# A change to a kernel

A Trainium2 kernel in Tile for eight cores. Each change is traced through the code before it is run; then its result is given, and at the end why.

## The inputs

From the reference program:

~~~python
D_MODEL = 1024
BATCH = 1
SEQ = 256
DEPTH = 2
MEM_LEN = 256
CONV_WIDTH = 256
CONV_K = 3
RET_HEADS = 4
RET_QK_DIM = 64
RET_V_DIM = 128
RET_CHUNK = 128
RET_QK = RET_HEADS * RET_QK_DIM
RET_V = RET_HEADS * RET_V_DIM
ROPE_BASE = 10000.0
SG_GROUPS = 4
SG_GROUP_DIM = 64
SG_WIDTH = SG_GROUPS * SG_GROUP_DIM
SG_CHUNK = 128
N_BRANCH = 3
XA_HEADS = 4
XA_HEAD_DIM = D_MODEL // XA_HEADS
D_FF = -(-8 * D_MODEL // (3 * 256)) * 256
EPS = 1e-6
IN_WIDTHS = (CONV_WIDTH, CONV_WIDTH, CONV_WIDTH,
             RET_QK, RET_QK, RET_V, RET_V,
             2 * SG_WIDTH,
             N_BRANCH * D_MODEL)
IN_COLS = int(sum(IN_WIDTHS))
IN_SPLITS = [int(s) for s in np.cumsum(IN_WIDTHS)[:-1]]
kernel_name = "hybrid_conv_retention_sgu_xattn_block"
_drawn_inputs = setup_float32
def setup_float32(seed: int = 0) -> dict:
    key = jax.random.key(0)
    ks = jax.random.split(key, 32)
    L = DEPTH
    f32 = jnp.float32
    def w(k, shape, fan_in):
        return jax.random.normal(k, shape, f32) * (fan_in ** -0.5)
    def gain(k, shape):
        return 1.0 + 0.02 * jax.random.normal(k, shape, f32)
    return {
        "x": jax.random.normal(ks[0], (BATCH, SEQ, D_MODEL), f32),
        "mem": jax.random.normal(ks[1], (BATCH, MEM_LEN, D_MODEL), f32),
        "norm_mix": gain(ks[2], (L, D_MODEL)),
        "w_in": w(ks[3], (L, D_MODEL, IN_COLS), D_MODEL),
        "conv_w": 0.5 * jax.random.normal(ks[4], (L, CONV_K, CONV_WIDTH), f32),
        "w_a_out": w(ks[5], (L, CONV_WIDTH, D_MODEL), CONV_WIDTH),
        "ret_gn": gain(ks[6], (L, RET_V)),
        "w_b_out": w(ks[7], (L, RET_V, D_MODEL), RET_V),
        "sg_ln": gain(ks[8], (L, SG_WIDTH)),
        "sg_w": w(ks[9], (L, SG_GROUPS, SG_CHUNK, SG_CHUNK), SG_CHUNK),
        "sg_b": 1.0 + 0.1 * jax.random.normal(ks[10], (L, SG_GROUPS, SG_CHUNK), f32),
        "w_c_out": w(ks[11], (L, SG_WIDTH, D_MODEL), SG_WIDTH),
        "w_o": w(ks[12], (L, D_MODEL, D_MODEL), D_MODEL),
        "norm_xa": gain(ks[13], (L, D_MODEL)),
        "norm_mem": gain(ks[14], (L, D_MODEL)),
        "xa_q": w(ks[15], (L, D_MODEL, D_MODEL), D_MODEL),
        "xa_k": w(ks[16], (L, D_MODEL, D_MODEL), D_MODEL),
        "xa_v": w(ks[17], (L, D_MODEL, D_MODEL), D_MODEL),
        "xa_o": w(ks[18], (L, D_MODEL, D_MODEL), D_MODEL),
        "norm_ffn": gain(ks[19], (L, D_MODEL)),
        "w1": w(ks[20], (L, D_MODEL, D_FF), D_MODEL),
        "w3": w(ks[21], (L, D_MODEL, D_FF), D_MODEL),
        "w2": w(ks[22], (L, D_FF, D_MODEL), D_FF),
        "final_norm": gain(ks[23], (D_MODEL,)),
    }
def setup_float32(seed=0):
    import zlib
    import numpy as np
    out = dict(_drawn_inputs(seed))
    spreads = {}
    factors = {'ret_gn': 6.311,
     'sg_ln': 8.0,
     'norm_xa': 8.0,
     'norm_mem': 8.0,
     'norm_ffn': 3.065,
     'final_norm': 2.906}
    for name, (base, spread) in spreads.items():
        noise = np.random.default_rng([zlib.crc32(name.encode()), seed]).standard_normal(out[name].shape)
        drawn = base * np.exp(spread * noise) if base else spread * noise
        out[name] = __import__('jax').numpy.asarray(drawn.astype(out[name].dtype))
    for name, factor in factors.items():
        out[name] = (out[name] * factor).astype(out[name].dtype)
    return out
def setup_inputs():
    return {k: jnp.asarray(v).astype(jnp.bfloat16) for k, v in setup_float32(0).items()}
~~~

## The kernel

This version passes the check below. Parts that the changes do not touch are left out, as marked.

~~~python
import numpy as np
HOOK = {}
import concourse.bass as bass
from concourse import mybir
F32 = mybir.dt.float32
BF = mybir.dt.bfloat16
FP = mybir.dt.float16
ACT = mybir.ActivationFunctionType
ALU = mybir.AluOpType
AX = mybir.AxisListType
ET = mybir.EngineType
EPS = 1e-6
ALL = ("core_a", "core_b", "hbm")
HEAD = ("core_a", "core_b")
def input_shard_spec():
    return {
        "conv_w": (None, None, ALL),
        "w_a_out": (None, None, ALL),
        "ret_gn": (None, HEAD),
        "w_b_out": (None, None, ALL),
        "sg_ln": (None, HEAD),
        "sg_w": (None, HEAD, None, None),
# ... lines 23 to 30 left out
        "w3": (None, None, ALL),
        "w2": (None, ALL, None),
    }
def _tables():
    idx = np.arange(128, dtype=np.float64)
    dec = np.zeros((8, 128, 2, 128))
    for r in range(8):
        h, n = r // 2, r % 2
        lg = np.log(1.0 - 2.0 ** (-5.0 - h))
        d = idx[None, :] - idx[:, None]
        dec[r, :, 0] = np.where(d >= 0, np.exp(lg * np.maximum(d, 0)), 0.0) * 0.125
        if n:
            dec[r, :, 1] = np.exp(lg * (d + 128)) * 0.125
    inv = 10000.0 ** (-np.arange(32, dtype=np.float64) / 32)
    rope = np.zeros((128, 2, 3, 2, 32))
    for i, off in enumerate((0, 0, -128)):
        a = (idx + off)[:, None] * inv[None, :]
        rope[:, 0, i, 0] = rope[:, 0, i, 1] = np.cos(a)
        rope[:, 1, i, 0] = -np.sin(a)
        rope[:, 1, i, 1] = np.sin(a)
    trilT = (idx[:, None] <= idx[None, :]).astype(np.float64)
    unit = np.concatenate([np.eye(128), trilT], 1)
    flag = np.zeros((8, 128, 1))
    flag[1::2] = 1.0
    percore = np.concatenate([dec.reshape(8, 128, 256), flag], 2)
    return unit.astype(mybir.dt.np(BF)), rope.reshape(128, -1).astype(np.float32), percore.astype(np.float32)
class _Op:
    __slots__ = ("lab", "cols", "i", "eng", "run", "dur", "deps", "succ", "pri", "start", "end", "kind", "xfer", "tiles", "left", "ready", "res")
def _span(ap):
    off = ap.offset
    if not isinstance(off, int):
        return None
    row = ap.ap[0][0]
    lo = off % row if row else off
    return lo, lo + sum((n - 1) * s for s, n in ap.ap[1:]) + 1
def _cols(ap):
    n = 1
    for _, m in ap.ap[1:]:
        n *= m
    return n
class Recorder:
    HOP, RAW = 170, 70
    def __init__(self, tc, depth):
        self.tc, self.depth = tc, depth
        self.ops, self.acc, self.use, self.prev, self.seq = [], {}, {}, {}, {}
    def tile(self, pool, shape, dt, name, tag, bufs=1):
        t = pool.tile(shape, dt, name=name, tag=tag, bufs=bufs)
        nm = t[:].tensor.name
        s = self.seq.setdefault(tag, [])
        if len(s) >= bufs:
            self.prev[nm] = s[-bufs]
        s.append(nm)
        return t
    def add(self, eng, run, outs, ins, dur, kind="c", xfer=0):
        o = _Op()
        o.lab = ",".join(a.tensor.name for a in outs)
        o.i, o.eng, o.run, o.dur, o.kind, o.xfer = len(self.ops), eng, run, dur, kind, xfer
        o.deps, o.succ = {}, []
        for ap, w in [(a, True) for a in outs] + [(a, False) for a in ins]:
            ap, hint = ap if isinstance(ap, tuple) else (ap, None)
            t = ap.tensor
            if ap.space.name == "DRAM":
                continue
            nm = t.name
            used = self.use.setdefault(nm, set())
            if nm in self.prev:
                for p in self.use.get(self.prev[nm], ()):
                    o.deps.setdefault(p, 0)
            if ap.space.name == "PSUM":
                l = self.acc.get(nm)
                if l is not None and l != o.i:
                    o.deps[l] = max(o.deps.get(l, 0), 0 if self.ops[l].eng == eng else 1)
                self.acc[nm] = o.i
            else:
                sp = hint or _span(ap)
                for (j, sp2, w2) in self.acc.get(nm, ()):
                    if j != o.i and (w or w2) and (sp is None or sp2 is None or (sp[0] < sp2[1] and sp2[0] < sp[1])):
                        o.deps[j] = max(o.deps.get(j, 0), 1 if w2 else 0)
                self.acc.setdefault(nm, []).append((o.i, sp, w))
            used.add(o.i)
        o.deps.pop(o.i, None)
        self.ops.append(o)
        return o
    def lat(self, a, b, raw):
        if a.kind == "load":
            return 950
        if a.kind == "exch":
            return 450 if raw else 0
        if a.eng == b.eng:
            return self.RAW if raw and a.eng != "PE" else 0
        return self.HOP
    def schedule(self):
        ops = self.ops
        for o in ops:
            o.left = len(o.deps)
            o.ready = 0
            for d in o.deps:
                ops[d].succ.append(o)
        for o in reversed(ops):
            o.pri = max([self.lat(o, s, s.deps[o.i]) + s.pri for s in o.succ], default=0) + o.dur
            if o.kind == "load":
                o.pri += o.xfer + 1400
            elif o.kind == "exch":
                o.pri += o.xfer + 500
        free, avail, fifo, loads = {}, {}, 0, []
        for o in ops:
            avail.setdefault(o.eng, [])
            free[o.eng] = 0
            if not o.left:
                avail[o.eng].append(o)
        done = 0
        while done < len(ops):
            best = None
            for e, av in avail.items():
                if not av:
                    continue
                f = free[e]
                if e == "SP" and len(loads) >= self.depth:
                    f = max(f, loads[-self.depth].end)
                m = min(max(f, o.ready) for o in av)
                c = max((o for o in av if max(f, o.ready) <= m + 100), key=lambda o: (o.pri, -o.i))
                st = max(f, c.ready)
                if best is None or st < best[0]:
                    best = (st, c)
            st, o = best
            avail[o.eng].remove(o)
            o.start = st
            free[o.eng] = st + o.dur
            o.end = st + o.dur
            if o.kind == "load":
                fifo = max(fifo, st + 1400) + o.xfer
                o.end = fifo
                loads.append(o)
            elif o.kind == "exch":
                fifo = max(fifo, st + 500) + o.xfer
                o.end = fifo
            done += 1
            for s in o.succ:
                s.ready = max(s.ready, o.end + self.lat(o, s, s.deps[o.i]))
                s.left -= 1
                if not s.left:
                    avail[s.eng].append(s)
        return sorted(ops, key=lambda o: (o.start, o.i))
class Eng:
    def __init__(self, rec, real, key):
        self._r, self._e, self._k = rec, real, key
    def __getattr__(self, name):
        fn, rec, key = getattr(self._e, name), self._r, self._k
        def call(*a, **k):
            hints, a = a, [x[0] if isinstance(x, tuple) else x for x in a]
            aps = [x for x in a if hasattr(x, "tensor")]
            outs = [v for n, v in k.items() if n in ("out", "accum_out") and v is not None]
            ins = [v for n, v in k.items() if n not in ("out", "accum_out") and hasattr(v, "tensor")]
            if "out" not in k:
                outs.append(aps[0])
                aps = aps[1:]
            ins += aps
            c = _cost(key, name, outs, ins, a, k)
            known = {id(x[0]): x for x in hints if isinstance(x, tuple)}
            o = rec.add(key, lambda: fn(*a, **k), outs, [known.get(id(x), x) for x in ins], c)
            mv = ins[-1] if name == "matmul" else ins[0] if ins else None
            o.cols = _cols(outs[-1]) * ((4 if name == "matmul" else 2) if key == "PE" and mv.dtype == F32 else 1)
            o.lab += ":" + name
            return o
        return call
def _cost(key, name, outs, ins, a, k):
    n = _cols(outs[-1])
    wide = any(x.dtype == F32 or x.space.name == "PSUM" for x in outs + ins if _cols(x) > 1)
    if key == "PE":
        mv = ins[-1] if name == "matmul" else ins[0]
        c = max(n, 64) * 0.47 + 4
        return c * (4 if name == "matmul" and mv.dtype == F32 else 2 if mv.dtype == F32 else 1)
    if key == "ACT":
        c = 55 + 0.83 * _cols(ins[0])
        return c + 93 * sum(hasattr(k.get(x), "tensor") for x in ("scale", "bias", "accum_out"))
    if key == "DVE":
        if name in ("memset",):
            return 100 + 0.5 * n
        if name in ("bn_stats", "reduce_max"):
            return 65 + 1.05 * _cols(ins[0])
        if name in ("tensor_scalar", "tensor_copy"):
            return 68 + n * (0.52 if ins[0].space.name == "PSUM" or wide else 0.3) + 60 * (n > 8)
        return 68 + (1.04 if wide else 0.52) * n
    if k.get("op") == ALU.pow or ALU.pow in a:
        return 346 + 160 * n
    return 140 + 2.1 * n
def kernel(tc, ins, outs):
    nc = tc.nc
    rec = Recorder(tc, 4)
    V, S, G, PE = (Eng(rec, x, y) for x, y in ((nc.vector, "DVE"), (nc.scalar, "ACT"), (nc.gpsimd, "POOL"), (nc.tensor, "PE")))
    Q = nc.sync
    unit_np, rope_np, percore_np = _tables()
    utab = nc.inline_tensor(unit_np, name="utab")
    rtab = nc.inline_tensor(rope_np, name="rtab")
    ptab = nc.inline_tensor(percore_np, name="ptab")
    GROUPS = [list(range(8))]
    SYNC = mybir.DependencyInfo(mybir.DependencyClass.Sync, mybir.DependencyReason.DATA)
    from contextlib import ExitStack
    with ExitStack() as es:
        wp = es.enter_context(tc.sbuf_pool(name="wp", bufs=1))
        xp = es.enter_context(tc.sbuf_pool(name="xp", bufs=1))
        tp = es.enter_context(tc.sbuf_pool(name="tp", bufs=1))
        cp = es.enter_context(tc.psum_pool(name="cp", bufs=1))
        def T(shape, dt, name, tag=None, bufs=1):
            return rec.tile(tp, shape, dt, name, tag or name, bufs)
        def W(shape, dt, name, tag=None):
            return rec.tile(wp, shape, dt, name, tag or name)
        cnt = [0]
        def BK(i, dt=F32):
            cnt[0] += 1
            return rec.tile(cp, [128, 512 if dt == F32 else 1024], dt, f"k{i}_{cnt[0]}", f"b{i}")
        keys = []
        ex = {}
        def exbuf(nm, ap, layers=(0, 1)):
            for l in layers:
                ex[nm, l] = ap
                keys.append((nm, l))
        cvr = xp.tile([128, 2, 256], FP, name="cvr")
        sgr = xp.tile([64, 8, 128], FP, name="sgr")
        rtr = xp.tile([128, 8, 2, 128], FP, name="rtr")
        mgr = xp.tile([128, 2, 8, 2, 128], FP, name="mgr")
        vtr = [xp.tile([128, 8, 256], FP, name=f"vtr{i}") for i in range(2)]
        ptr = xp.tile([128, 8, 2, 128], FP, name="ptr")
        X2, X3, X4, FFR = (xp.tile([128, 2, 8, 128], FP, name=nm) for nm in ("X2", "X3", "X4", "FFR"))
        shared = [cvr, sgr, rtr, mgr, vtr[0], vtr[1], ptr, X2, X3, X4, FFR]
        exbuf("cv", cvr[:])
        exbuf("sg", sgr[:])
        exbuf("rt", rtr[:], (0,))
        exbuf("rt", rtr[:, :, 0:1], (1,))
        exbuf("vt", vtr[0][:], (0,))
        exbuf("vt", vtr[1][:], (1,))
        exbuf("pt", ptr[:])
        for c in range(2):
            exbuf(f"mg{c}", mgr[:, c], (0,))
            exbuf(f"mg{c}", mgr[:, c, :, 0:1], (1,))
            exbuf(f"x2{c}", X2[:, c])
            exbuf(f"x3{c}", X3[:, c])
            exbuf(f"ff{c}", FFR[:, c])
            exbuf(f"x4{c}", X4[:, c])
        pid_s = Q.partition_id()
        pid_v = nc.vector.partition_id()
        pid_p = nc.tensor.partition_id()
        pid_a = nc.scalar.partition_id()
        na = pid_a & 1
        nv = pid_v & 1
        jv = pid_v & 6
        np_ = pid_p & 1
        h2 = pid_s & 6
        dmas = []
        def D(out, in_, lim=True):
            run = min(out.ap[-1][1], in_.ap[-1][1]) * 2
            if len(out.ap) == 3 and out.ap[1][0] == out.ap[2][1] and in_.ap[1][0] == in_.ap[2][1]:
                run *= out.ap[1][1]
            size = out.ap[0][1] * _cols(out) * (4 if out.dtype == F32 else 2)
            def go():
                i = Q.dma_start(out=out, in_=in_)
                if len(dmas) >= rec.depth:
                    tc.add_manual_dep(i.ins, dmas[-rec.depth].ins.name, SYNC, reason="bounded number of loads in flight")
                dmas.append(i)
                return i
            rec.add("SP", go, [out], [], 60, "load", size / (330 if run >= 512 else 180 if run >= 128 else 146) + 20)
        x_in = ins["x"][0].rearrange("(c p) d -> p c d", p=128)
        mem_in = ins["mem"][0].rearrange("(c p) d -> p c d", p=128)
        xn = W([128, 2, 1024], BF, "xn")
        uni = W([128, 256], BF, "uni")
        gvec = W([56, 128], BF, "gvec")
        gsrc = [ins[nm].rearrange("l (k p) -> (l k) p", p=128) for nm in ("norm_mix", "norm_xa", "norm_ffn")]
        gsrc.append(ins["final_norm"].rearrange("(k p) -> k p", p=128))
        for i in range(2):
            D(gvec[i * 16:(i + 1) * 16, :], gsrc[i])
        D(xn[:, 0], x_in[:, 0], False)
        D(uni[:], utab[:, :], False)
        D(xn[:, 1], x_in[:, 1], False)
        for i in range(2, 4):
            D(gvec[i * 16:i * 16 + gsrc[i].shape[0], :], gsrc[i], False)
        wA, wZ, wC, wG = {}, {}, {}, {}
        wa, wb, wc, wo_, wk, wq, wv, xo, w1, w3, w2 = ({} for _ in range(11))
        cvd, gnt, lnt, sgw, sgb = ({} for _ in range(5))
        def w_in(l):
            return ins["w_in"][l].rearrange("(k p) c -> p k c", p=128)
        def load_A(l):
            w = w_in(l)
            A = wA[l] = W([128, 8, 256], BF, f"wA{l}", "wA")
            for a in range(2):
                ks = slice(a * 4, a * 4 + 4)
                D(A[:, ks, 0:64], w[:, ks, bass.ds(768 + h2 * 32, 64)], l)
                D(A[:, ks, 64:128], w[:, ks, bass.ds(1024 + h2 * 32, 64)], l)
                D(A[:, ks, 128:256], w[:, ks, bass.ds(1280 + h2 * 64, 128)], l)
        def load_Z(l):
            w = w_in(l)
            Z = wZ[l] = W([128, 8, 448], BF, f"wZ{l}", "wZ")
            for a in range(2):
                ks = slice(a * 4, a * 4 + 4)
                D(Z[:, ks, 0:64], w[:, ks, bass.ds(2304 + h2 * 32, 64)], l)
                D(Z[:, ks, 64:320], w[:, ks, 2560:2816], l)
                D(Z[:, ks, 320:448], w[:, ks, bass.ds(1792 + h2 * 64, 128)], l)
        def load_C(l):
            w = w_in(l)
            C = wC[l] = W([128, 8, 96], BF, f"wC{l}", "wC")
            for i in range(3):
                D(C[:, :, i * 32:(i + 1) * 32], w[:, :, bass.ds(i * 256 + pid_s * 32, 32)])
        def load_gates(l):
            w = w_in(l)
            t = wG[l] = W([128, 8, 3, 128], BF, f"wG{l}", "wG")
            for i in range(3):
                for a in range(2):
                    ks = slice(a * 4, a * 4 + 4)
                    D(t[:, ks, i], w[:, ks, bass.ds(2816 + i * 1024 + pid_s * 128, 128)])
        small_raw = {}
        def load_small(l):
            r = small_raw[l] = {}
            for nm, shape, src in (("cvw", [32, 3], ins["conv_w"][l].rearrange("k c -> c k")),
# ... lines 343 to 346 left out
                r[nm] = W(shape, BF, f"{nm}r{l}")
                D(r[nm][:], src, False)
            lnt[l] = r["ln"]
        def ld(dct, l, name, shape, src, parts=1):
            t = dct[l] = W(shape, BF, f"{name}{l}", name)
            m = shape[1] // parts
            for a in range(parts):
                D(t[:, a * m:(a + 1) * m], src[:, a * m:(a + 1) * m])
        def load_outs(l):
            t = wa[l] = W([128, 2, 128], BF, f"wa{l}", "wa")
            src = ins["w_a_out"][l].rearrange("(r t p) c -> t r p c", r=8, t=2, p=16)
            for i in range(2):
                D(t[:, i], src[i])
            ld(wc, l, "wc", [64, 4, 128], ins["w_c_out"][l].rearrange("(k p) c -> p k c", p=64))
            ld(wb, l, "wb", [128, 4, 128], ins["w_b_out"][l].rearrange("(k p) c -> p k c", p=128))
        def load_wo(l):
            ld(wo_, l, "wo_", [128, 8, 128], ins["w_o"][l].rearrange("(k p) c -> p k c", p=128), 2)
        def load_wk(l):
            ld(wk, l, "wk", [128, 8, 256], ins["xa_k"][l].rearrange("(p k) c -> p k c", k=8), 2)
        def load_wq(l):
            ld(wq, l, "wq", [128, 8, 256], ins["xa_q"][l].rearrange("(k p) c -> p k c", p=128), 2)
        def load_wv(l):
            ld(wv, l, "wv", [128, 8, 128], ins["xa_v"][l].rearrange("(p k) c -> p k c", k=8))
        def load_xo(l):
            ld(xo, l, "xo", [128, 8, 128], ins["xa_o"][l].rearrange("(k p) c -> p k c", p=128), 2)
        def load_ffn(l):
            ld(w1, l, "w1", [128, 8, 352], ins["w1"][l].rearrange("(k p) c -> p k c", p=128), 4)
            ld(w3, l, "w3", [128, 8, 352], ins["w3"][l].rearrange("(k p) c -> p k c", p=128), 4)
            t = w2[l] = W([128, 3, 1024], BF, f"w2{l}", "w2")
            for i in range(2):
                D(t[:, i], ins["w2"][l, i * 128:i * 128 + 128])
            D(t[0:96, 2], ins["w2"][l, 256:352])
        load_A(0)
        memn = W([128, 2, 1024], BF, "memn")
        pct = W([128, 257], F32, "pct")
        rope_t = W([128, 384], F32, "rope")
        gmr = W([128, 2, 8], BF, "gmr")
        D(rope_t[:], rtab[:, :], False)
        D(gmr[:], ins["norm_mem"].rearrange("l (p k) -> p l k", k=8), False)
        D(memn[:, 0], mem_in[:, 0], False)
        D(memn[:, 1], mem_in[:, 1], False)
        D(pct[:], ptab[bass.ds(pid_s, 1)].rearrange("o p f -> (o p) f"), False)
        load_wk(0)
        load_Z(0)
        load_C(0)
        load_small(0)
        load_gates(0)
        load_outs(0)
        load_wq(0)
        xs = W([128, 2, 128], BF, "xs")
        D(xs[:], x_in[:, :, bass.ds(pid_s * 128, 128)])
        load_wv(0)
        load_wo(0)
        load_xo(0)
        load_ffn(0)
        idb = uni[:, 0:128]
        trilT = uni[:, 128:256]
        rope = rope_t[:].rearrange("p (a i f) -> p a i f", a=2, i=3)
        dec = pct[:, 0:256].rearrange("p (a c) -> p a c", a=2)
        flag = pct[:, 256:257]
        wz = W([128, 256], BF, "wz")
        G.memset(wz[:], 0.0)
        onef = W([128, 128], F32, "onef")
        oneb = W([128, 1], BF, "oneb")
        mhalf = W([128, 2], F32, "mhalf")
        zp = W([32, 258], FP, "zp")
        hdp = [W([128, 384], FP, f"hdp{c}") for c in range(2)]
        G.memset(onef[:], 1.0)
        G.memset(oneb[:], 1.0)
        G.memset(mhalf[:], -0.5)
        G.memset(zp[:], 0.0)
        for c in range(2):
            G.memset(hdp[c][:], 0.0)
        idf = W([128, 128], F32, "idf")
        idh = W([128, 128], FP, "idh")
        V.tensor_copy(idf[:], idb)
        V.tensor_copy(idh[:], idb)
        fbank = [6]
        def FB(dt=F32):
            fbank[0] = 13 - fbank[0]
            return BK(fbank[0], dt)
        def warm(n, w=256):
            if n:
                ps = FB()
                for _ in range(n):
                    PE.matmul(ps[:, 0:w], wz[:, 0:128], wz[:, 0:w], start=True, stop=True)
        psg = BK(5, BF)
        PE.transpose(psg[:, 0:56], gvec[:], idb[0:56, 0:56])
# ... lines 435 to 438 left out
        def split_gain(dst, src):
            V.tensor_scalar(dst[:, 1], src, 2097153.0, None, ALU.mult)
            V.tensor_tensor(dst[:, 0], dst[:, 1], src, ALU.subtract)
            V.tensor_tensor(dst[:, 0], dst[:, 1], dst[:, 0], ALU.subtract)
            V.tensor_tensor(dst[:, 1], src, dst[:, 0], ALU.subtract)
# ... lines 444 to 450 left out
        def gain_mul(out, in_, i, l, ks):
            n = ks.stop - ks.start
            V.tensor_tensor(out[:, ks], in_[:, ks], gb16[:, i, l, ks].unsqueeze(2).to_broadcast([128, n, 128]), ALU.mult)
        def gmix(l, k): return gT[:, l * 8 + k:l * 8 + k + 1]
        def gxa(l, k): return gT[:, 16 + l * 8 + k:16 + l * 8 + k + 1]
        def gffn(l, k): return gT[:, 32 + l * 8 + k:32 + l * 8 + k + 1]
        def gfin(k): return gT[:, 48 + k:48 + k + 1]
# ... lines 458 to 471 left out
        def rstd_of(out, src, n, scale, eps, l):
            t = T([128, 2], F32, f"rt_{out.name}", tag="rst_t", bufs=2)
            V.tensor_scalar(t[:, 0:n], src, scale, eps, ALU.mult, ALU.add)
            G.tensor_tensor(out[:, 0:n], t[:, 0:n], mhalf[:, 0:n], ALU.pow)
        with tc.collective(replica_groups=GROUPS, shared_outs=[t[:] for t in shared], sems=len(keys)) as cc:
            sem = {k: cc.sems[i] for i, k in enumerate(keys)}
            def exch(nm, l, src, pat, a2a=False, sizes=None):
                dst = ex[nm, l]
                kw = {"rearrange" if a2a else "repeat": pat, "sizes": sizes}
                def go():
                    n0 = {i.name for i in nc.all_instructions()}
                    inc = cc.remote_dma_broadcast_einops(dst, src, remote_sem=sem[nm, l], **kw)
                    new = [i.name for i in nc.all_instructions() if i.name not in n0]
                    cc.wait_inc(sem[nm, l], inc, acquire=[dst])
                    return new
                rec.add("POOL", go, [dst], [src], 60, "exch", {"cv": 364, "sg": 364, "rt": 728 * (2 - l)}.get(nm, 728 * (2 - l) if nm[:2] == "mg" else 1456 if nm in ("vt", "pt") else 728))
            mmT = {}
            tabs = {}
            def mem_sq(c):
                if c == 0:
                    tabs["mss"] = T([128, 2], F32, "mss")
                    tabs["mr"] = T([128, 2], F32, "mr")
                junk = T([128, 1024], BF, f"junkm{c}", tag="junkt")
                S.activation(junk[:], memn[:, c], ACT.Square, accum_out=tabs["mss"][:, c:c + 1])
                if c == 1:
                    rstd_of(tabs["mr"], tabs["mss"][:], 2, 1.0 / 1024, EPS, 0)
            def mem_spread():
                dm = T([128, 2, 128], F32, "dm", tag="dg")
                ps = FB()
                for c in range(2):
                    V.tensor_scalar(dm[:, c], idf[:], tabs["mr"][:, c:c + 1], None, ALU.mult)
                    PE.matmul(ps[:, c * 128:(c + 1) * 128], onef[:], dm[:, c], start=True, stop=True)
                Rm = tabs["Rm"] = W([128, 256], F32, "Rm")
                S.activation(Rm[:], ps[:, 0:256], ACT.Copy)
            def mm_gains():
                V.tensor_copy(gmT[:], gmr[:])
                split_gain(gms, gmT[:, 0])
            def mm_half(l, j):
                if j == 0:
                    mmT[l] = W([128, 2 - l, 8, 256], FP, f"mm{l}")
                ps = FB(BF)
                pv = ps[:].rearrange("p (k r) -> p k r", k=4)
                for k4 in range(4):
                    k = 4 * j + k4
                    for c in range(2):
                        PE.transpose(pv[:, k4, c * 128:(c + 1) * 128], memn[:, c].rearrange("p (d k) -> p k d", k=8)[:, k], idb)
                tabs["mm", j] = pv
            def mm_evac(l, j):
                pv = tabs["mm", j]
                for k4 in range(4):
                    k = 4 * j + k4
                    for t in range(2 - l):
                        g = gmT[:, 1, k:k + 1] if l else gms[:, t, k:k + 1]
                        if j == 1:
                            S.activation(mmT[l][:, t, k], pv[:, k4], ACT.Copy, scale=g)
                        else:
                            V.tensor_scalar(mmT[l][:, t, k], pv[:, k4], g, None, ALU.mult)
            def t_K(l, db, half):
                n = 2 - l
                if db == 0 and half == 0:
                    tabs["kt", l] = T([128, 2, n, 256], FP, f"kt{l}", tag="kt")
                if half == 0 and (l or not db):
                    tabs["kps"] = FB()
                o = 0 if l else 256 * db
                ps = tabs["kps"][:, o:o + 256]
                kt = tabs["kt", l]
                for k in range(half * 4, half * 4 + 4):
                    for t in range(n):
                        PE.matmul(ps, wk[l][:, k, db * 128:(db + 1) * 128], mmT[l][:, t, k],
                                  start=(k == 0 and t == 0), stop=(k == 7 and t == n - 1))
                if half == 1:
                    tabs["kp", l, db] = ps
# ... lines 544 to 585 left out
            def t_V(l):
                ps = FB()
                for k in range(8):
                    for t in range(2 - l):
                        PE.matmul(ps[:, 0:256], wv[l][:, k], mmT[l][:, t, k], start=(k == 0 and t == 0), stop=(k == 7 and t == 1 - l))
                vt = T([128, 256], FP, f"vt{l}", tag="vt")
                V.tensor_tensor(vt[:], ps[:, 0:256], tabs["Rm"][:], ALU.mult)
                exch("vt", l, vt[:], "R p f -> S p R f")
# ... lines 594 to 603 left out
            def queue_tabs(l):
                L = []
                if l:
                    for j in range(2):
                        L.append(lambda j=j: (mm_half(1, j), mm_evac(1, j)))
                    L.append(lambda: t_V(l))
                    for db in range(2):
                        L.append(lambda db=db: (t_K(l, db, 0), t_K(l, db, 1)))
                    for db in range(2):
                        L.append(lambda db=db: t_wqT(l, db))
                    for j in range(4):
                        L.append(lambda j=j: t_A(l, j))
                else:
                    for db in range(2):
                        L.append(lambda db=db: t_wqT(l, db))
                    L.append(lambda: t_V(l))
                    for j in range(4):
                        L.append(lambda j=j: t_A(l, j))
                for hh in range(2):
                    L.append(lambda hh=hh: t_B(l, hh))
                for f in L:
                    f()
            def sq_stat(sq, c, ps, col):
                for k in range(8):
                    PE.matmul(ps[:, col:col + 1], sq[:, c, k], oneb[:], start=(k == 0), stop=(k == 7))
            xres = None
            for l in range(2):
                n = 2 - l
                DT = F32 if l == 0 else FP
                ident = idf if l == 0 else idh
                if l == 0:
                    ss = T([128, 2], F32, "xss")
                    junk = T([128, 1024], BF, "junk2", tag="junkt")
                    for c in range(2):
                        S.activation(junk[:], xn[:, c], ACT.Square, accum_out=ss[:, c:c + 1])
                    rst = T([128, 2], F32, "rst0")
                    rstd_of(rst, ss[:], 2, 1.0 / 1024, EPS, 0)
                    Ht = [T([128, 8, 2, 128], FP, f"H{t}", tag=f"H{t}") for t in range(2)]
                    H = [h[:].rearrange("p k c r -> p c k r") for h in Ht]
                    for bank, ks in ((3, (0, 1, 2)), (4, (3, 4, 5)), (5, (6, 7))):
                        ps = BK(bank, BF)
                        pv = ps[:].rearrange("p (k c r) -> p k c r", k=4, c=2)
                        for i, k in enumerate(ks):
                            for c in range(2):
                                PE.transpose(pv[:, i, c], xn[:, c, k * 128:(k + 1) * 128], idb)
                        for i, k in enumerate(ks):
                            for t in range(2):
                                if bank == 3:
                                    S.activation(Ht[t][:, k], pv[:, i], ACT.Copy, scale=gxs[:, t, k:k + 1])
                                else:
                                    V.tensor_scalar(Ht[t][:, k], pv[:, i], gxs[:, t, k:k + 1], None, ALU.mult)
                    wAl, wZl, wCl, wGl = (w[0][:] for w in (wA, wZ, wC, wG))
                else:
                    Hg = T([128, 2, 8, 128], FP, "Hg", tag="H0")
                    H = [Hg]
                    sq = T([128, 2, 8, 128], BF, "sqm", tag="sq")
                    for c in range(2):
                        for a in range(2):
                            gain_mul(Hg[:, c], X4[:, c], 0, 1, slice(4 * a, 4 * a + 4))
                    S.activation(sq[:, 0], X4[:, 0], ACT.Square)
                    S.activation(sq[:, 1, 0:4], X4[:, 1, 0:4], ACT.Square)
                    V.tensor_tensor(sq[:, 1, 4:8], X4[:, 1, 4:8], X4[:, 1, 4:8], ALU.mult)
                    wAl, wZl, wCl, wGl = (w[1][:] for w in (wA, wZ, wC, wG))
                def own(t, k):
                    ap = H[t][:, bass.ds(np_, 1), k].rearrange("p o f -> p (o f)")
                    return ap if l else (ap, (k * 256, k * 256 + 256))
                psA = BK(0)
                psZ = BK(1)
                psAo = psA[:].rearrange("p (b f) -> p b f", b=4)[:, 0:4:3]
                def bank_a():
                    for k in ((0, 3, 1, 4, 2, 5, 6, 7) if l == 0 else range(8)):
                        for t in range(n):
                            st, sp = (k == 0 and t == 0), (k == 7 and t == n - 1)
                            PE.matmul(psA[:, 128:320], H[t][:, 0, k], wAl[:, k, 64:256], start=st, stop=sp, skip_group_check=True)
                            PE.matmul(psAo, own(t, k), wAl[:, k].rearrange("p (b f) -> p b f", b=2), start=False, stop=sp, skip_group_check=True)
                if l == 1:
                    pst = BK(3)
# ... lines 681 to 687 left out
                def f_ro():
                    V.tensor_scalar(roh[:], ro[:], 0.5, None, ALU.mult)
                    V.tensor_tensor(ro2[:, 0:1], ro[:], ro[:], ALU.mult)
                    V.tensor_tensor(ro2[:, 1:2], ro[:], roh[:], ALU.mult)
                    V.tensor_tensor(rk2[:, 0:1], rst[:, 0:1], rst[:, 0:1], ALU.mult)
                    V.tensor_scalar(dec2[:, 0], dec[:, 0], ro2[:, 0:1], None, ALU.mult)
                    V.tensor_scalar(dec2[:, 1], dec[:, 1], rk2[:, 0:1], None, ALU.mult)
                def bank_z(ks=range(8)):
                    for k in ks:
                        for t in range(n):
                            st, sp = (k == 0 and t == 0), (k == 7 and t == n - 1)
                            PE.matmul(psZ[:, 0:448], own(t, k), wZl[:, k], start=st, stop=sp)
                def f_stat():
                    if l == 1:
                        sq_stat(sq, 0, pst, 0)
                        sq_stat(sq, 1, pst, 1)
                        rstd_of(rst, pst[:, 0:2], 2, 1.0 / 1024, EPS, l)
                    V.tensor_tensor(d[:], rst[:, 1:2], rst[:, 0:1], ALU.subtract)
                    V.scalar_tensor_tensor(ro[:], d[:], flag, rst[:, 0:1], ALU.mult, ALU.add)
                R_ = {}
                def rt(nm, shape, dt):
                    R_[nm] = T(shape, dt, f"{nm}{l}", tag=nm)
                    return R_[nm]
                def f_v():
                    S.activation(rt("vO", [128, 128], DT)[:], psA[:, 384:512], ACT.Copy)
                    S.activation(rt("vP", [128, 128], DT)[:], psA[:, 192:320], ACT.Copy)
                def f_rope():
# ... lines 715 to 719 left out
                    V.tensor_tensor(t2[:, :, 32:64], qk[:, :, 0:32], rope[:, 1, :, 32:64], ALU.mult)
                    V.tensor_tensor(tr[:], t1[:], t2[:], ALU.add)
                def f_pqt():
                    pqt = R_["pqt"] = BK(3, DT)
                    for i in range(3):
                        PE.transpose(pqt[0:64, i * 128:(i + 1) * 128], R_["tr"][:, i], ident[:])
                def f_qT():
                    S.activation(rt("qT", [64, 3, 128], DT)[:], R_["pqt"][0:64, 0:384].rearrange("p (i c) -> p i c", i=3), ACT.Copy)
                def f_dg():
                    dg = rt("dg", [128, 2, 128], F32)
                    for c in range(2):
                        V.tensor_scalar(dg[:, c], idf[:], rst[:, c:c + 1], None, ALU.mult)
                def f_psR():
                    ps = R_["psR"] = BK(4)
                    for c in range(2):
                        PE.matmul(ps[:, c * 128:(c + 1) * 128], onef[:], R_["dg"][:, c], start=True, stop=True)
                def f_Rb():
                    Rb = rt("Rb", [128, 256], F32)
                    S.activation(Rb[:], R_["psR"][:, 0:256], ACT.Copy)
                    R2 = rt("R2", [32, 256], F32)
                    G.tensor_tensor(R2[:], Rb[0:32], Rb[0:32], ALU.mult)
                def f_S():
                    ps = R_["psS"] = BK(4)
                    qT = R_["qT"]
                    for i in range(2):
                        PE.matmul(ps[:, i * 128:(i + 1) * 128], qT[:, 1 + i], qT[:, 0], start=True, stop=True)
                def f_Sm():
                    V.tensor_tensor(rt("Sm", [128, 2, 128], DT)[:], R_["psS"][:, 0:256].rearrange("p (a c) -> p a c", a=2), dec2[:], ALU.mult)
                def f_O():
                    ps = R_["psO"] = BK(0)
                    PE.matmul(ps[:, 0:128], R_["Sm"][:, 0], R_["vO"][:], start=True, stop=False)
                    PE.matmul(ps[:, 0:128], R_["Sm"][:, 1], R_["vP"][:], start=False, stop=True)
                def f_ostat():
                    st6, mv, rg = rt("st6", [128, 6], F32), rt("mv", [128, 2], F32), rt("rg", [128, 2], F32)
                    V.bn_stats(st6[:], R_["psO"][:, 0:128])
                    V.bn_aggr(mv[:], st6[:])
                    rstd_of(rg, mv[:, 1:2], 1, ro2[:, 0:1], EPS, l)
                def f_c1():
                    c1 = rt("c1", [128, 1], F32)
                    V.tensor_tensor(c1[:], R_["rg"][:, 0:1], ro2[:, 1:2], ALU.mult)
                    V.tensor_scalar(rt("dgc", [128, 128], DT)[:], ident[:], c1[:], None, ALU.mult)
                def f_thg():
                    S.activation(rt("thg", [128, 128], F32)[:], psZ[:, 320:448], ACT.Tanh, scale=roh[:])
                def f_sgt():
                    V.scalar_tensor_tensor(rt("sgt", [128, 128], F32)[:], R_["thg"][:], 1.0, psZ[:, 320:448], ALU.add, ALU.mult)
                def f_r1():
                    V.scalar_tensor_tensor(rt("r1", [128, 128], DT)[:], R_["psO"][:, 0:128], R_["mv"][:, 0:1], R_["sgt"][:], ALU.subtract, ALU.mult)
                def f_prt():
                    ps = R_["prt"] = BK(3)
                    PE.matmul(ps[:, 0:128], R_["r1"][:], R_["dgc"][:], start=True, stop=True)
                def f_rtp():
                    rtp = rt("rtp", [128, n, 128], FP)
                    S.activation(rtp[:, 0], R_["prt"][:, 0:128], ACT.Copy, scale=gnt[l][:])
                    if n == 2:
                        V.scalar_tensor_tensor(rtp[:, 1], R_["prt"][:, 0:128], gnt[l][:], rtp[:, 0], ALU.mult, ALU.subtract)
                    exch("rt", l, rtp[:], "R p t f -> S p R t f")
                def f_z1():
                    zx, zs = (rt(nm, [128, 320], F32) for nm in ("zx", "zs"))
                    S.activation(zx[:], psZ[:, 0:320], ACT.Copy, scale=ro[:])
                    S.activation(zs[:], psZ[:, 0:320], ACT.Square, scale=ro[:])
                    V.scalar_tensor_tensor(zs[:], zs[:], 1.0 / 0.044715, zx[:], ALU.add, ALU.mult)
                def f_z2():
                    S.activation(R_["zs"][:], R_["zs"][:], ACT.Tanh, scale=0.7978845608028654 * 0.044715)
                def f_z3():
                    zx = R_["zx"]
                    V.scalar_tensor_tensor(zx[:], R_["zs"][:], 1.0, zx[:], ALU.add, ALU.mult)
                    z6, zmv, zr = rt("z6", [128, 6], F32), rt("zmv", [128, 2], F32), rt("zr", [128, 2], F32)
                    V.bn_stats(z6[:], zx[:, 64:320])
                    V.bn_aggr(zmv[:], z6[:])
                    rstd_of(zr, zmv[:, 1:2], 1, 1.0, 4 * EPS, l)
                def f_vh():
                    V.scalar_tensor_tensor(rt("vh", [128, 64], DT)[:], R_["zx"][:, bass.ds(64 + jv * 32, 64)], R_["zmv"][:, 0:1], lnt[l][:], ALU.subtract, ALU.mult)
                def f_wsr():
                    V.tensor_scalar(rt("wsr", [128, 128], DT)[:], sgw[l][:], R_["zr"][:, 0:1], None, ALU.mult)
                def f_psV():
                    ps = R_["psV"] = BK(4)
                    PE.matmul(ps[:, 0:64], R_["wsr"][:], R_["vh"][:], start=True, stop=True)
                def f_yc():
                    V.scalar_tensor_tensor(rt("yc", [128, 64], DT)[:], R_["psV"][:, 0:64], sgb[l][:], R_["zx"][:, 0:64], ALU.add, ALU.mult)
                def f_pyt():
                    ps = R_["pyt"] = BK(0, DT)
                    PE.transpose(ps[0:64, 0:128], R_["yc"][:], ident[:])
                def f_sgp():
                    sgp = rt("sgp", [64, 128], FP)
                    S.activation(sgp[:], R_["pyt"][0:64, 0:128], ACT.Copy, scale=0.5)
                    exch("sg", l, sgp[:], "R p f -> S p R f")
                def f_conv():
                    psC = R_["psC"] = BK(2)
                    pc = psC[0:96, 0:256].rearrange("p (c r) -> p c r", c=2)
                    for k in range(8):
                        PE.matmul(pc, wCl[:, k], H[0][:, :, k], start=(k == 0), stop=(k == 7))
                def f_cev():
                    psC = R_["psC"]
                    ac, ab = rt("ac", [32, 256], F32), rt("ab", [32, 256], F32)
                    S.activation(ac[:], psC[32:64, 0:256], ACT.Copy)
                    S.activation(ab[:], psC[64:96, 0:256], ACT.Copy)
                    G.tensor_tensor(ac[:], ac[:], R_["R2"][:], ALU.mult)
                def f_ab():
                    ab = R_["ab"]
                    G.tensor_tensor(ab[:], ab[:], R_["Rb"][0:32], ALU.mult)
                def f_zp():
                    V.tensor_tensor(zp[:, 2:258], R_["psC"][0:32, 0:256], R_["ac"][:], ALU.mult)
                def f_tap():
                    for i in range(3):
                        PE.matmul(R_["psC"][0:32, 256:512], cvd[l][:, i], zp[:, i:i + 256], start=(i == 0), stop=(i == 2))
                def f_cvp():
                    cvp = rt("cvp", [32, 256], FP)
                    V.tensor_tensor(cvp[:], R_["psC"][0:32, 256:512], R_["ab"][:], ALU.mult)
                    exch("cv", l, cvp[:], "R (t p) f -> S (R p) t f", sizes={"t": 2, "p": 16})
                gth = T([128, 3, 2, 128], F32, f"gth{l}", tag="gth")
                gb = {}
                def gate(i, hf):
                    if hf == 0:
                        gb[i] = (BK(5), 0)
                    b, o = gb[i]
                    ps = b[:, o:o + 256].rearrange("p (c r) -> p c r", c=2)
                    for k in range(hf * 4, hf * 4 + 4):
                        PE.matmul(ps, wGl[:, k, i], H[0][:, :, k], start=(k == 0), stop=(k == 7))
                def gpost(i):
                    b, o = gb[i]
                    ps = b[:, o:o + 256].rearrange("p (c r) -> p c r", c=2)
                    V.tensor_tensor(gth[:, i], ps, R_["Rb"][:].rearrange("p (c r) -> p c r", c=2), ALU.mult)
                    S.activation(gth[:, i], gth[:, i], ACT.Tanh, scale=0.5)
# ... lines 843 to 981 left out
                for k in range(8):
                    for t in range(n):
                        PE.matmul(psc[:, 0:256], X2[:, bass.ds(np_, 1), k].rearrange("p o f -> p (o f)"), At[:, t, k],
                                  start=(k == 0 and t == 0), stop=(k == 7 and t == n - 1))
                    if k == 4:
                        psa = BK(3)
# ... lines 988 to 1002 left out
                for mt in range(2):
                    PE.matmul(ppt[:, mt * 128:(mt + 1) * 128], Pm[:, mt * 128:(mt + 1) * 128], dgp[:], start=True, stop=True)
                ptp = T([128, 2, 128], FP, f"ptp{l}", tag="ptp")
                S.activation(ptp[:], ppt[:, 0:256].rearrange("p (m r) -> p m r", m=2), ACT.Copy)
# ... lines 1007 to 1012 left out
                x3h = T([128, 2, 128], FP, f"x3h{l}", tag="x3h")
                x3 = T([128, 256], F32, f"x3f{l}", tag="xres", bufs=2)
                for c in range(2):
                    cs = slice(c * 128, c * 128 + 128)
                    for h in range(4):
                        for mt in range(2):
                            PE.matmul(p3[c][:, 0:128], Bm[:, h, mt], ptr[:, 2 * h + c, mt], start=(h == 0 and mt == 0), stop=(h == 3 and mt == 1))
                    V.tensor_tensor(x3h[:, c], p3[c][:, 0:128], x2[:, cs], ALU.add)
                    exch(f"x3{c}", l, x3h[:, c], "R p f -> S p R f")
                for c in range(2):
                    cs = slice(c * 128, c * 128 + 128)
                    V.tensor_tensor(x3[:, cs], p3[c][:, 0:128], x2[:, cs], ALU.add)
                if l == 0:
                    queue_tabs(1)
# ... lines 1027 to 1033 left out
                def ffn_mid(c):
                    th = T([128, 352], F32, f"th{l}{c}", tag="th", bufs=2)
                    S.activation(th[:], pu[c][0][:, 0:352], ACT.Tanh, scale=rfh[c][:])
                    V.scalar_tensor_tensor(th[:], th[:], 1.0, pu[c][0][:, 0:352], ALU.add, ALU.mult)
                    V.scalar_tensor_tensor(hdp[c][:, 0:352], th[:], rf2[c][:], pu[c][1][:, 0:352], ALU.mult, ALU.mult)
                def ffn_T(c):
                    pt = BK(4, FP)
                    for i in range(3):
                        PE.transpose(pt[:, i * 128:(i + 1) * 128], hdp[c][:, i * 128:(i + 1) * 128], idh[:])
                    S.activation(hT[:, c], pt[:, 0:384].rearrange("p (i r) -> p i r", i=3), ACT.Copy)
# ... lines 1044 to 1048 left out
                for c in range(2):
                    for k in range(8):
                        PE.matmul(pu[c][0][:, 0:352], hf[:, c, k], w1[l][:, k], start=(k == 0), stop=(k == 7))
                        PE.matmul(pu[c][1][:, 0:352], hf[:, c, k], w3[l][:, k], start=(k == 0), stop=(k == 7))
                        if k == 3:
                            sq_stat(sq, c, psf, c)
                            rf = T([128, 1], F32, f"rf{l}{c}", tag="rf", bufs=2)
                            rstd_of(rf, psf[:, c:c + 1], 1, 1.0 / 1024, EPS, l)
                            rfh[c] = T([128, 1], F32, f"rfh{l}{c}", tag="rfh", bufs=2)
                            V.tensor_scalar(rfh[c][:], rf[:], 0.5, None, ALU.mult)
                            rf2[c] = T([128, 1], F32, f"rf2{l}{c}", tag="rf2", bufs=2)
                            V.tensor_tensor(rf2[c][:], rf[:], rfh[c][:], ALU.mult)
                    ffn_mid(c)
                ffn_T(0)
                for c in range(2):
                    if c == 1:
                        ffn_T(1)
                    for b in range(2):
                        ps = BK(2 * c + b)
                        for e in range(4):
                            dd = 4 * b + e
                            for i, wd in enumerate((128, 128, 96)):
                                PE.matmul(ps[:, e * 128:(e + 1) * 128], w2[l][0:wd, i, dd * 128:(dd + 1) * 128], hT[0:wd, c, i], start=(i == 0), stop=(i == 2))
                        pv = ps[:].rearrange("p (e r) -> p e r", e=4)
                        if b:
                            V.tensor_copy(ffp[:, c, 4:8], pv)
                        else:
                            S.activation(ffp[:, c, 0:4], pv, ACT.Copy)
                    exch(f"ff{c}", l, ffp[:, c], "R p S f -> S p R f", a2a=True)
                p4 = [BK(4), BK(0)]
                if l == 0:
                    load_ffn(1)
                x4h = T([128, 2, 128], FP, f"x4h{l}", tag="x4h")
                for c in range(2):
                    cs = slice(c * 128, c * 128 + 128)
                    for k in range(8):
                        PE.matmul(p4[c][:, 0:128], idh[:], FFR[:, c, k], start=(k == 0), stop=(k == 7))
                    V.tensor_tensor(x4h[:, c], p4[c][:, 0:128], x3[:, cs], ALU.add)
                    exch(f"x4{c}", l, x4h[:, c], "R p f -> S p R f")
                if l == 0:
                    xres = T([128, 256], F32, "x4f", tag="xres", bufs=2)
                    for c in range(2):
                        cs = slice(c * 128, c * 128 + 128)
                        V.tensor_tensor(xres[:, cs], p4[c][:, 0:128], x3[:, cs], ALU.add)
            sq = T([128, 2, 8, 128], BF, "sqe", tag="sq")
            ott = T([128, 2, 1024], BF, "ott", tag="H0")
            for c in range(2):
                S.activation(sq[:, c, 0:4], X4[:, c, 0:4], ACT.Square)
                V.tensor_tensor(sq[:, c, 4:8], X4[:, c, 4:8], X4[:, c, 4:8], ALU.mult)
            for c in range(2):
                pst = BK(4)
                sq_stat(sq, c, pst, 0)
                rl = T([128, 1], F32, f"rl{c}")
                rstd_of(rl, pst[:, 0:1], 1, 1.0 / 1024, EPS, 1)
                for b in range(2):
                    ps = BK(2 * c + b)
                    for k4 in range(4):
                        PE.matmul(ps[:, k4 * 128:(k4 + 1) * 128], X4[:, c, 4 * b + k4], gfd[:, 4 * b + k4], start=True, stop=True)
                    o = ott[:, c, b * 512:(b + 1) * 512]
                    if b:
                        V.tensor_scalar(o, ps[:], rl[:], None, ALU.mult)
                    else:
                        S.activation(o, ps[:], ACT.Copy, scale=rl[:])
                for b in range(2):
                    dst, src = outs[0][0, c * 128:(c + 1) * 128, b * 512:(b + 1) * 512], ott[:, c, b * 512:(b + 1) * 512]
                    rec.add("SP", lambda dst=dst, src=src: Q.dma_start(out=dst, in_=src), [], [src], 60)
            HOOK["rec"] = rec
            order = [rec.ops[i] for i in HOOK["order"]] if "order" in HOOK else rec.schedule()
            with tc.manual_schedule(engines={ET.PE, ET.DVE, ET.Activation, ET.Pool, ET.SP}):
                for o in order:
                    o.res = o.run()
~~~

## The check

Each version is built for the chip and then run in the instruction-level simulator with its race detector on. The run must end, and the outputs must be finite and agree with the reference within bounds. A version can fail by a data race, a semaphore race, a deadlock, NaN or inf, wrong values, a read of memory that it has not written, or a refusal by the build. The simulator fills memory that was never written with NaN and refuses most reads of bytes that still belong to an earlier tile. Tile gives a tile its slot at its first write; tiles of one tag take their slots in the order in which the code first writes them, while other ready work may be reordered; a deadlock over slots is found when the kernel is built.

## Change 1, to the kernel above

~~~diff
--- before.py
+++ after.py
@@ -55,7 +55,7 @@
     percore = np.concatenate([dec.reshape(8, 128, 256), flag], 2)
     return unit.astype(mybir.dt.np(BF)), rope.reshape(128, -1).astype(np.float32), percore.astype(np.float32)
 class _Op:
-    __slots__ = ("lab", "cols", "i", "eng", "run", "dur", "deps", "succ", "pri", "start", "end", "kind", "xfer", "tiles", "left", "ready", "res")
+    __slots__ = ("lab", "cols", "depth", "i", "eng", "run", "dur", "deps", "succ", "pri", "start", "end", "kind", "xfer", "tiles", "left", "ready", "res")
 def _span(ap):
     off = ap.offset
     if not isinstance(off, int):
@@ -83,6 +83,7 @@
         return t
     def add(self, eng, run, outs, ins, dur, kind="c", xfer=0):
         o = _Op()
+        o.depth = self.depth
         o.lab = ",".join(a.tensor.name for a in outs)
         o.i, o.eng, o.run, o.dur, o.kind, o.xfer = len(self.ops), eng, run, dur, kind, xfer
         o.deps, o.succ = {}, []
@@ -238,7 +239,9 @@
         cnt = [0]
         def BK(i, dt=F32):
             cnt[0] += 1
-            return rec.tile(cp, [128, 512 if dt == F32 else 1024], dt, f"k{i}_{cnt[0]}", f"b{i}")
+            w = 256 if i == 5 else 512
+            return rec.tile(cp, [128, w if dt == F32 else 2 * w], dt, f"k{i}_{cnt[0]}", f"b{i}")
+        idle = cp.tile([128, 256], F32, name="idle", tag="b5i", bufs=1)
         keys = []
         ex = {}
         def exbuf(nm, ap, layers=(0, 1)):
@@ -284,11 +287,12 @@
             size = out.ap[0][1] * _cols(out) * (4 if out.dtype == F32 else 2)
             def go():
                 i = Q.dma_start(out=out, in_=in_)
-                if len(dmas) >= rec.depth:
-                    tc.add_manual_dep(i.ins, dmas[-rec.depth].ins.name, SYNC, reason="bounded number of loads in flight")
+                depth = o.depth
+                if len(dmas) >= depth:
+                    tc.add_manual_dep(i.ins, dmas[-depth].ins.name, SYNC, reason="bounded number of loads in flight")
                 dmas.append(i)
                 return i
-            rec.add("SP", go, [out], [], 60, "load", size / (330 if run >= 512 else 180 if run >= 128 else 146) + 20)
+            o = rec.add("SP", go, [out], [], 60, "load", size / (330 if run >= 512 else 180 if run >= 128 else 146) + 20)
         x_in = ins["x"][0].rearrange("(c p) d -> p c d", p=128)
         mem_in = ins["mem"][0].rearrange("(c p) d -> p c d", p=128)
         xn = W([128, 2, 1024], BF, "xn")
@@ -642,7 +646,7 @@
                     H = [h[:].rearrange("p k c r -> p c k r") for h in Ht]
                     for bank, ks in ((3, (0, 1, 2)), (4, (3, 4, 5)), (5, (6, 7))):
                         ps = BK(bank, BF)
-                        pv = ps[:].rearrange("p (k c r) -> p k c r", k=4, c=2)
+                        pv = ps[:].rearrange("p (k c r) -> p k c r", c=2, r=128)
                         for i, k in enumerate(ks):
                             for c in range(2):
                                 PE.transpose(pv[:, i, c], xn[:, c, k * 128:(k + 1) * 128], idb)
@@ -1114,6 +1118,11 @@
                     rec.add("SP", lambda dst=dst, src=src: Q.dma_start(out=dst, in_=src), [], [src], 60)
             HOOK["rec"] = rec
             order = [rec.ops[i] for i in HOOK["order"]] if "order" in HOOK else rec.schedule()
+            for o, x in zip(rec.ops, HOOK.get("depth", [])):
+                o.depth = x
+            dum = HOOK.get("dum", [0] * len(rec.ops))
             with tc.manual_schedule(engines={ET.PE, ET.DVE, ET.Activation, ET.Pool, ET.SP}):
                 for o in order:
+                    for _ in range(dum[o.i]):
+                        nc.tensor.matmul(idle[:], wz[:, 0:128], wz[:], start=False, stop=False, skip_group_check=True)
                     o.res = o.run()
~~~

### Trace

1. The hunks in order.
 - `_Op.__slots__` gains `"depth"`, and `add` sets `o.depth = self.depth`. Python state only.
 - `BK` gives tag `b5` a width of 256 F32 or 512 two-byte elements. The other tags keep 512 or 1024.
 - `idle = cp.tile([128, 256], F32, name="idle", tag="b5i", bufs=1)` adds a ninth PSUM tag in pool `cp`.
 - `D`'s `go` reads `o.depth` in place of `rec.depth`, and the op returned by `rec.add` is bound to `o`.
 - The rearrange of the layer 0 transpose banks names `c=2, r=128` in place of `k=4, c=2`.
 - At the end, `HOOK["depth"]` may overwrite depths, and `HOOK["dum"]` may place matmuls into `idle`.

2. Slots. Does the assignment `o.depth` have a place? `__slots__` lists `"depth"`, and `Recorder(tc, 4)` sets `self.depth` in `__init__` before any `add`. Every op gets 4. The slot entry closes it.

3. The closure in `D`. Does `go` see the right `o`? The line `o = rec.add("SP", go, [out], [], 60, "load", ...)` makes `o` local to that call of `D`, so each load has its own cell. `add` only stores `run`; `go` runs in the last loop, at `o.res = o.run()`. By then the cell is filled. The loop variable `o` of `kernel` is another variable and cannot replace it.

4. The bound on loads, by hand. For the first four loads `len(dmas)` is 0, 1, 2, 3, below 4, so there is no edge. The fifth has length 4 and takes an edge on `dmas[-4]`, the first load. Load 21 takes an edge on load 17, and the last load on the one four before it. `rec.depth` was 4 as well, so the edges equal the old ones and point only backwards in the issued order. No cycle can come from them.

5. The hooks. The file starts with `HOOK = {}`, and the printed code writes only `HOOK["rec"] = rec`.
 - `HOOK.get("depth", [])` is empty, so the `zip` yields nothing and no depth changes.
 - `HOOK.get("dum", [0] * len(rec.ops))` gives a zero for each op. `o.i` runs from 0 to `len(rec.ops) - 1`, so `dum[o.i]` is in range for the first, a middle and the last op.
 - `range(0)` emits no matmul.
 So `nc.tensor.matmul(idle[:], wz[:, 0:128], wz[:], start=False, ...)` is never issued. No read of `wz` before its memset and no new neighbour on TensorE can arise. The order comes from `rec.schedule()`.

6. Does the narrower bank change the recorder's order? `_cost` and `_cols` use the access patterns of operands, not the tile's width. The operands on `b5` keep their shapes. For PSUM, `add` tracks by tensor name, and `rec.tile` keeps its chain by tag, still `b5` with `bufs` 1. `idle` does not go through `rec.tile`, so `prev`, `seq` and `cnt` are as before. Dependencies and priorities are unchanged.

7. Bank 5 users against the new width.
 - `psg = BK(5, BF)` is now [128, 512] BF, and `psg[:, 0:56]` is written. It fits.
 - The layer 0 entry `(5, (6, 7))` has two values of k, two of c and 128 columns: 2 × 2 × 128 = 512 BF elements, exactly the tile.
 - `gate` takes `(BK(5), 0)` and writes `b[:, 0:256]`, exactly 256 F32. `gpost` reads the same span.
 Lines 843 to 981 are left out, and whether they call `BK(5)` cannot be said.

8. The rearrange. `"p (k c r) -> p k c r"` with `c=2, r=128` infers k as 1024/256 = 4 for banks 3 and 4, and 512/256 = 2 for bank 5. Banks 3 and 4 use i = 0, 1, 2; bank 5 uses i = 0, 1. For bank 3, `pv[:, 2, 1]` covers elements 640 to 767, as before. With the old `k=4`, bank 5 would have had r = 64 and a 128-column transpose would not have fitted; the new form avoids that.

9. PSUM space, in bytes per partition. Tags `b0` to `b4`, `b6` and `b7` are 2048 each: 7 × 2048 = 14336. `b5` is 256 × 4 = 1024 (or 512 × 2 = 1024). `b5i` is 256 × 4 = 1024. The sum is 16384, which is the 16 KiB of a partition exactly. So the raw bytes fit with nothing spare. Question: does Tile round each tag to a bank? The language description says PSUM is padded to one bank. Nine rounded tags with slots would be 18432 bytes, and the build would find no space. Against that, a tile gets its slot at its first write, and `idle` has none, by step 5. The written tags are then eight, at most 16384 bytes even when rounded. Whether a never-written tag still reserves room is not shown, so this stays a real risk of a refusal without being proved.

10. Could a two-KiB tag straddle two banks if nothing is rounded? `idle` is created before any `BK`. The first `BK` call printed is `psg = BK(5, BF)`; `FB` and `warm` are only defined before it. In creation order `idle` and `b5` would fill bytes 0 to 2047, and each later tag would start on a multiple of 2048. If room followed first writes without rounding, a tag after `b5` could start at 1024; with rounding it could not. The Trainium skill's PSUM page holds one matmul output to one bank, so a straddle would matter, but creation order or padding prevents it.

11. Could the half bank create a collision or wrong accumulation? The Trainium skill's PSUM page says a first matmul clears the written bits of the whole 2 KiB bank on the quadrants it writes. `gate` uses `start=(k == 0)` and finishes at k = 7 on `b5`. The other half would be `idle`, where no partial sum ever lives. No engine accesses `idle`, so no second engine meets `b5` through it. `range(dum[o.i])` with zero closes both.

12. Weighing. Executed instructions, edges and spans match the earlier version apart from the place of `b5`. The one fault with any weight is space: the ninth tag, if padded and reserved though never written, would be refused. The bytes add up to 16384 exactly, and `idle` is never written. The riskiest new item is the allocation of `idle`; `dum = HOOK.get("dum", [0] * len(rec.ops))` keeps it without a first write. The forecast is a pass, with a refusal for space as the alternative.

Verdict before the run: it passes the check (chance of passing: 63 in 100).

### Result

The version was refused by the build.

~~~text
ValueError: Not enough space for pool "cp" with 18 kb per partition, max_allocated=0 in MemoryType.PSUM. There was 8 banks left
Pool allocated at kernel.py:234
~~~

## Trying a fix

Step 9 named this risk. The message's 18 kb for pool "cp" is nine tags, `b0` to `b7` and `b5i`, each padded to 2 KiB, against "8 banks left". `b5i` counts although `idle` is never written, and the narrower `b5` saves nothing; both must share one padded slot.

~~~diff
--- before.py
+++ after.py
@@ -240,7 +240,9 @@
         def BK(i, dt=F32):
             cnt[0] += 1
-            w = 256 if i == 5 else 512
-            return rec.tile(cp, [128, w if dt == F32 else 2 * w], dt, f"k{i}_{cnt[0]}", f"b{i}")
-        idle = cp.tile([128, 256], F32, name="idle", tag="b5i", bufs=1)
+            t = rec.tile(cp, [128, 512 if dt == F32 else 1024], dt, f"k{i}_{cnt[0]}", f"b{i}")
+            if i == 5:
+                spare[t[:].tensor.name] = t[:, 256:512] if dt == F32 else None
+            return t
+        spare = {}
         keys = []
         ex = {}
@@ -1122,7 +1124,10 @@
                 o.depth = x
             dum = HOOK.get("dum", [0] * len(rec.ops))
+            idle = None
             with tc.manual_schedule(engines={ET.PE, ET.DVE, ET.Activation, ET.Pool, ET.SP}):
                 for o in order:
-                    for _ in range(dum[o.i]):
-                        nc.tensor.matmul(idle[:], wz[:, 0:128], wz[:], start=False, stop=False, skip_group_check=True)
+                    for _ in range(dum[o.i] if idle is not None else 0):
+                        nc.tensor.matmul(idle, wz[:, 0:128], wz[:], start=False, stop=False, skip_group_check=True)
                     o.res = o.run()
+                    for nm in o.lab.split(":")[0].split(","):
+                        idle = spare.get(nm, idle)
~~~

Eight tags of 2 KiB make 16 KiB, so the pool fits. With `c=2, r=128`, a 1024-element bank gives k = 4 as before. The idle half is now columns 256 to 511 of the F32 `b5` tile last written, and two-byte tiles get no dummies. Without hooks nothing extra is issued. New risks are the unused slice and the name lookup; with `dum` set, a left-out use of that half would clash. Both weigh little here. Chance of passing: 96 in 100.

The patched version passed the check.

The pass confirms that eight padded tags fit, not the dummy path: the printed `HOOK` holds no `dum`, and the patched version was not run on a chip. "both must share one padded slot" is too strong, since any cure leaving eight one-bank tags fits. The patch cures the fault. It gives up the narrower `b5`, the separate `idle` tile, and dummies before the first F32 `b5` tile or while a two-byte one was written last.

## Why change 1 failed

The deciding rule comes from the language description: a PSUM tile is padded to one bank, and tiles of one tag share that tag's `bufs` slots. The pool is sized from the tiles requested, whether or not an instruction writes them. Before the change, `bufs=1` and exactly eight tags protected these lines: `BK` is called with 0 to 5, and `FB` alternates between 6 and 7. Each had one bank of the partition's eight.

On a chip. The build refuses this version, so no program exists and nothing reaches a chip.

On a chip. The build refuses this version, so no program exists and nothing reaches a chip.

The trace in hindsight. Step 9 went wrong. It formed the right total, "Nine rounded tags with slots would be 18432 bytes", and then set it aside with "a tile gets its slot at its first write, and `idle` has none". That rule says when a tile receives a slot during scheduling; it says nothing of how large the pool is. The step left open whether a tag without a write reserves room, but the forecast leaned on its reserving none.

The raw sum of 16384 in the same step is a correct addition but does not measure the allocation, since padding leaves no PSUM slot of 1024 bytes. Step 10's layout, with `idle` and `b5` in bytes 0 to 2047, was put for the case without rounding, and that case does not arise; its remark that padding prevents a straddle holds. Step 11's sentence that the other half of the bank of `b5` "would be `idle`" does not hold: with padding per tag the two tiles could not share a bank. Step 12 repeated the error by resting its pass on `idle` having no first write. The patched version reaches the shared bank by making the spare half a slice of the `b5` tile itself.

To carry over. When a change adds a tag to a PSUM pool, count tags times `bufs` in whole banks, however narrow the tile. Count a tile that is requested but never written as well.
